# A change to a kernel

A Trainium2 kernel in raw Bass. Each change is traced through the code before it is run; then its result is given, and at the end why.

## The inputs

From the reference program:

~~~python
D_MODEL = 1024
BATCH = 1
SEQ = 512
DEPTH = 2
N_MEM = 256
N_MIXERS = 2
N_A = (DEPTH + 1) // 2
N_B = DEPTH // 2
MIX_WIDTH = D_MODEL
MEM_HEADS = 4
MEM_HEAD_DIM = MIX_WIDTH // 4 // MEM_HEADS
MEM_WIDTH = MEM_HEADS * MEM_HEAD_DIM
MIXER_WIDTH = MIX_WIDTH - MEM_WIDTH
GLA_HEADS = 4
GLA_DV = MIXER_WIDTH // GLA_HEADS
GLA_DK = GLA_DV // 2
GLA_HK = GLA_HEADS * GLA_DK
GLA_GATE_RANK = 16
GLA_GATE_TAU = 16.0
GLA_CHUNK = 64
GLA_IN = 2 * GLA_HK + MIXER_WIDTH + GLA_GATE_RANK + MEM_WIDTH + MIX_WIDTH
DIL_GROUPS = ((128, 1), (512, 4), (2048, 16))
DIL_HEADS = 6
DIL_HEAD_DIM = MIXER_WIDTH // DIL_HEADS
DIL_IN = len(DIL_GROUPS) * 3 * MIXER_WIDTH + MEM_WIDTH + MIX_WIDTH
ROPE_THETA = 500000.0
ROPE_DIM = DIL_HEAD_DIM // 4
NORM_EPS = 1e-6
GRID_W = 64
CTX_LEN = 256
HEAD_DIM = 64
ROPE_THETA_2 = 10000.0
Q_BLOCK = 128
RMS_EPS = 1e-6
H_A = 8
NOPE_A = 64
ROPE_A = 32
V_A = 64
Q_LORA = 384
KV_LORA = 256
H_B = 8
KV_B = 2
G_B = H_B // KV_B
H_C = 16
WIN_R = 8
WIN_C = 16
def setup_inputs(seed=0):
    out = dict(first_inputs(seed))
    for name, value in second_inputs(seed + 1).items():
        if name != "x":
            out[name + "_2"] = value
    return out
def setup_inputs(seed=0):
    import zlib
    import numpy as np
    out = dict(_drawn_inputs(seed))
    spreads = {}
    factors = {'mem_norm_w': 8.0,
     'gla_norm_w': 3.603,
     'norm_mix_2': 3.303,
     'mla_q_norm_2': 8.0,
     'mla_kv_norm_2': 3.005,
     'gqa_q_norm_2': 8.0,
     'gqa_k_norm_2': 7.578,
     'na_rpb_2': 6.588,
     'moe_b_rg_2': 5.02,
     'moe_b_re_2': 5.18}
    for name, (base, spread) in spreads.items():
        noise = np.random.default_rng([zlib.crc32(name.encode()), seed]).standard_normal(out[name].shape)
        drawn = base * np.exp(spread * noise) if base else spread * noise
        out[name] = __import__('jax').numpy.asarray(drawn.astype(out[name].dtype))
    for name, factor in factors.items():
        out[name] = (out[name] * factor).astype(out[name].dtype)
    return out
~~~

## The kernel

This version passes the check below. Parts that the changes do not touch are left out, as marked.

~~~python
from contextlib import ExitStack
import numpy as np
import concourse.bass as bass
from concourse import mybir
F32 = mybir.dt.float32
U32 = mybir.dt.uint32
ALU = mybir.AluOpType
ACT = mybir.ActivationFunctionType
AX = mybir.AxisListType.X
P = 128
D = 1024
KT = D // P
SEQ, CTX, NMEM = 512, 256, 256
LT, CT = SEQ // P, CTX // P
ALLT = SEQ + CTX
NT = LT + CT
EPS = 1e-6
NEG = -1.0e30
NEXP, DEXP = 32, 512
MAXJ = ALLT // P - 1
NBLK = NEXP + 2 * ALLT // P - 1
# ... lines 22 to 30 left out
    def up(self, key=None):
        s = self.counter
        s.count += 1
        self.count = s.count
        if key is not None:
            assert (self.stage, key) not in s.marks, (self.stage, s.name, key)
            s.marks[self.stage, key] = s.count
        return s.sem, s.unit
    def at(self, key):
        s = self.counter
        return s.sem, (1 if s.board.plan is None else s.board.plan[s.name][self.stage, key]) * s.unit
    def last(self):
        assert self.count > 0, (self.stage, self.counter.name)
        return self.counter.sem, self.count * self.counter.unit
# ... lines 45 to 47 left out
    def sig(self, full, unit=1):
        if full not in self.views:
# ... lines 50 to 59 left out
def shape_constants():
# ... lines 61 to 67 left out
    def block(ok):
# ... lines 69 to 74 left out
    half = 16
# ... lines 76 to 90 left out
    cb, sb = axial(64)
# ... lines 92 to 101 left out
    for kc in range(64):
        for cc in range(64):
            cs = min(max(cc - 8, 0), 48)
            for half_ in range(2):
                if cs <= kc < cs + 16:
                    pick[32 * half_ + kc - cc + 15, kc, 64 * half_ + cc] = 1
                else:
# ... lines 109 to 114 stand in the diff
    return c
def build(nc, A, out, plan):
    ctx = ExitStack()
    with ctx:
        board = Board(nc, ctx, plan)
        sig, dma = board.sig, board.dma
        T, S, V, G, Q = nc.tensor, nc.scalar, nc.vector, nc.gpsimd, nc.sync
        named = {}
        def sb(stack, name, shape, dt=F32):
            named[name] = named.get(name, -1) + 1
            name = f"{name}_{named[name]}" if named[name] else name
            return stack.enter_context(nc.sbuf_tensor(name, shape, dt))
        PS = ctx.enter_context(nc.psum_tensor("PS", [P, 8, 512], F32))
        PF = PS[:, :, :].rearrange("p b c -> p (b c)")
        X = sb(ctx, "X", [P, NT, D])
        hT = sb(ctx, "hT", [P, KT, ALLT])
        OT = sb(ctx, "OT", [P, NT, D])
        ident = sb(ctx, "ident", [P, P])
        ones = sb(ctx, "ones", [P, P])
        small = sb(ctx, "small", [P, 64])
# ... lines 135 to 139 left out
        h_dram = nc.dram_tensor("h_dram", [ALLT, D], F32, kind="Internal").ap()
        y_dram = nc.dram_tensor("y_dram", [NBLK * P, D], F32, kind="Internal").ap()
# ... lines 142 to 156 left out
        def mm_acc(out_ap, pairs):
            n = len(pairs)
            for j, (a, b) in enumerate(pairs):
                ins = T.matmul(out_ap, a, b, start=j == 0, stop=j == n - 1)
            return ins
        const_in, zeroed = dma("start_const"), dma("y_zeroed")
# ... lines 163 to 170 left out
        def setup():
            Q.dma_start(X[:, CT, :], A["x"][0][0:P, :]).then_inc(*lat_in.up())
            Q.dma_start(gn0, bcast(A["norm_w"][0], D)).then_inc(*gain_in.up("first0"))
            for n in range(1, LT):
                Q.dma_start(X[:, CT + n, :], A["x"][0][n * P:(n + 1) * P, :]).then_inc(
                    *lat_in.up("x" if n == LT - 1 else None))
            Q.dma_start(ident[:], A["c_ident"]).then_inc(*const_in.up("ident"))
            V.memset(eps_c[:], EPS).then_inc(*ready0.up())
            V.memset(ones[:], 1.0).then_inc(*ready0.up())
            V.memset(OT[:, 0, :], 0.0).then_inc(*ready0.up("zeros"))
        mem, gm, gn0 = WB[:, 0:2 * D].rearrange("p (t d) -> p t d", d=D), WB[:, 2 * D:3 * D], WB[:, 6 * D:7 * D]
        def later_loads():
            Q.dma_start(X[:, :CT, :], A["ctx_2"][0].rearrange("(t p) d -> p t d", p=P)).then_inc(*c_in.up())
            with nc.allow_non_contiguous_dma("two vectors as columns"):
                Q.dma_start(cv[:, :, 0], A["c_2"][0].rearrange("(t p) -> p t", p=P)).then_inc(*c_in.up())
                Q.dma_start(cv[:, :, 1], A["c_ctx_2"].rearrange("(t p) -> p t", p=P)).then_inc(*c_in.up("c"))
            Q.wait_ge(*ready0.at("zeros"))
            for b in range(NEXP, NBLK):
                Q.dma_start(y_dram[b * P:(b + 1) * P, :], OT[:, 0, :]).then_inc(*zeroed.up())
        f_sumsq, f_rstd, f_rows = sig("first.sumsq"), sig("first.rstd"), sig("first.normed")
        f_turned, f_copied_v, f_copied_s = sig("first.turned"), sig("first.copied_v"), sig("first.copied_s")
        class FirstNorm:
            def __init__(self, name, tiles, gain, rows, dst, banks, at_small, loaded):
                self.name, self.tiles, self.gain, self.rows, self.dst = name, tiles, gain, rows, dst
                self.banks, self.at, self.loaded = banks, at_small, loaded
            def scalar(self):
                n, a = len(self.tiles), self.at
                for w in self.loaded:
                    S.wait_ge(*w)
                if self.name == "x":
                    S.wait_ge(*ready0.at("zeros"))
                for j in range(n):
                    S.activation(OT[:, a + j + 1 if a == 0 else 5, :], self.tiles[j], ACT.Square,
                                 accum_out=small[:, a + j:a + j + 1]).then_inc(*f_sumsq.up())
# ... lines 205 to 208 left out
                S.activation(small[:, 8 + a:8 + a + n], small[:, 8 + a:8 + a + n], ACT.Exp, scale=-0.5).then_inc(
# ... lines 210 to 245 left out
        class Attention:
# ... lines 247 to 312 left out
            def copy_out(self, u, x, mine):
                gs = self.groups(u)
                for i, g0, m, by_v in gs:
                    if by_v != mine:
                        continue
                    e, copy, done = (V, V.tensor_copy, self.PT_v) if mine else (S, S.copy, self.PT_s)
# ... lines 319 to 346 left out
        def unit_order(items, per_item, steps, turn_first):
            total = items * per_item
            order = [[f for _, f in steps(0)]]
# ... lines 350 to 375 left out
        def memory_attention(layer, more_loads):
            name = f"memory{layer}"
            UNITS = 2 * LT
            with ExitStack() as st:
# ... lines 380 to 394 left out
                order = [("project", 0), ("score", 0), ("score", 1), ("project", 1)]
# ... lines 396 to 505 left out
        def gate_project_norm(name, w_out, wg, tiles, last=None):
            nt = LT
            with ExitStack() as st:
                wo = sb(st, "wo", [P, KT, D])
                sg = [sb(st, f"sg{n}", [P, 512]) for n in range(2)]
                gains = [sb(st, f"gn{n}", [P, D]) for n in range(3 if last else 1)]
                wo_got, gains_in = dma("out.wo"), dma("out.gains_in")
                gate_mm, gate_silu, gated = sig("out.gate_mm"), sig("out.gate_silu"), sig("out.gated")
                turned, copied_v, copied_s = sig("out.turned"), sig("out.copied_v"), sig("out.copied_s")
                out_mm, added = sig("out.proj_mm"), sig("out.added")
                sumsq, rstd, normed = sig("out.sumsq"), sig("out.rstd"), sig("out.normed")
# ... lines 517 to 937 left out
        def dilated():
            H, AW = 6, 256
            BLK, NC = AW // P, 6 * D // AW
            with ExitStack() as st:
# ... lines 942 to 948 left out
                SHARED = (7, 5)
# ... lines 950 to 1198 left out
        def mixer_ab():
            with ExitStack() as st:
                cq = [sb(st, f"cq{j}", [P, ALLT]) for j in range(3)]
                ckv = [sb(st, f"ckv{j}", [P, ALLT]) for j in range(2)]
                kr = sb(st, "kr", [96, ALLT])
# ... lines 1204 to 1212 left out
                kb = sb(st, "kb", [P, ALLT])
# ... lines 1214 to 1333 left out
                        def copy(i):
                            S.wait_ge(*p_mm.at(key_of[i]))
                            what, f = jobs_all[i]
                            if what == "part":
                                (nm, dst, r, c0, m), s = f
                                a, z = SPANS[s]
                                out_, in_ = dst[r, a:z], PS[r, bank(i), 0:z - a]
                            elif what == "vb":
                                out_, in_ = vb[:, f, :], PS[:, bank(i), 0:P]
                            else:
                                out_, in_ = va[:, f, :], PS[:, bank(i), :]
                            S.copy(out_, in_).then_inc(*p_got.up(key_of[i]))
# ... lines 1346 to 1413 left out
                with ExitStack() as sh:
# ... lines 1415 to 1457 left out
                    W_BANK = {f: 6 + i % 2 for i, f in enumerate(shared)}
# ... lines 1459 to 1650 left out
                    def vector():
                        for f in order:
                            what, a = f
                            if f in W_BANK:
                                W = PS[:, W_BANK[f], :]
# ... lines 1656 to 1689 left out
                            elif what == "turn":
# ... lines 1691 to 1694 left out
                                bank, blocks, _ = groups(x)[i]
# ... lines 1696 to 1717 left out
        class bias_builder:
# ... lines 1719 to 1729 left out
            def sync(self):
                half = self.half
# ... lines 1732 to 1741 left out
            def tensor(self, a, z):
                half = self.half
# ... lines 1744 to 1774 left out
        def neighbours(bias_t, spare):
            E = NH // 2
            with ExitStack() as st:
# ... lines 1778 to 1804 left out
                order = [("q", 0), ("k", (0, 0)), ("k", (0, 1))]
# ... lines 1806 to 1810 left out
                W_BANK = {f: 6 + n % 2 for n, f in enumerate(shared)}
# ... lines 1812 to 1826 left out
                def tensor():
                    for f in order:
                        what, a = f
                        if f in W_BANK:
                            W = PS[:, W_BANK[f], :]
# ... lines 1832 to 1896 left out
                def turned_copied_s(x, i):
                    bank, blocks, by_v = groups(x)[i]
# ... lines 1899 to 1983 left out
        def project_and_mix(layer, w_out, tiles, turned_in=None):
            n_t = len(tiles)
            src_T = turned_in if turned_in is not None else hT
# ... lines 1987 to 1995 stand in the diff
                ov_e = sb(st, "ov_e", [P, 16], U32)
                spare = sb(st, "spare", [P, 4, D])
                stw = ExitStack()
                shapes = ([P, KT, DEXP], [P, KT, DEXP], [P, DEXP // P, D])
                W = [[sb(stw, f"W{w}{n}", shapes[w]) for n in range(2)] for w in range(3)]
                aT = sb(stw, "e_aT", [P, DEXP])
                free = hT[:].rearrange("p k c -> p (k c)").rearrange("p (r d) -> p r d", d=D)
                xe, y = [free[:, j, :] for j in range(2)], [free[:, 2 + j, :] for j in range(2)]
                xT = free[:, 4, :].rearrange("p (k c) -> p k c", k=KT)
                sg = [free[:, 5, j * DEXP:(j + 1) * DEXP] for j in range(2)]
                def load_w(w, e, n, up):
                    order = "a (p t) m -> p (a t) m" if w < 2 else "a (t p) m -> p (a t) m"
                    Q.dma_start(W[w][n][:], dram[w][bass.ds(e, 1)].rearrange(order, p=P)).then_inc(*up)
                wo = [W[c][1] for c in range(2)]
                rg = [W[2][1][:, who, :] for who in range(2)]
                tmp = W[2][1][:, 2, :].rearrange("p (a b) -> p a b", a=2)
                mw = W[2][1][:, 3, :]
                mg, ms = [spare[:, who, :] for who in who_all], [spare[:, 2 + who, :] for who in who_all]
                wr = sb(stw, "wr", [P, KT, 36])
                br = sb(stw, "br", [P, 36])
                Lg = sb(stw, "L", [P, n_t, 36])
# ... lines 2017 to 2022 stand in the diff
                red, m0, m1, m2, pg, e2 = (tile(x, 1) for x in ("red", "m0", "m1", "m2", "pg", "e2"))
                oh4, c4 = tile("oh4", 4), tile("c4", 4)
                C, R = tile("C", 32), tile("R", 32)
                O = sb(stw, "r_o", [P, 2, n_t, 32])
                prod = sb(stw, "r_prod", [P, 2, n_t, 32])
                c32 = prod[:, 0]
# ... lines 2029 to 2032 left out
                w_got, g_got, m_got, r_in = [dma(f"out.w{c}") for c in range(2)], dma("out.row_gate"), dma("front.m_got"), dma("route_in")
                turned, copied_v, copied_s = sig("out.turned"), sig("out.copied_v"), sig("out.copied_s")
                out_mm, out_step, added = sig("out.proj_mm"), sig("out.mixed"), sig("out.added")
                sumsq, rstd, normed = sig("norm.sumsq"), sig("norm.rstd"), sig("norm.normed")
                n_turned, n_copied_v, n_copied_s = sig("front.n_turned"), sig("front.n_copied_v"), sig("front.n_copied_s")
                stored = [dma(f"norm.y{j}") for j in range(2)]
                step, r_mm, r_exp, gains_done = sig("route_step"), sig("route.gate_mm"), sig("route.gate_exp"), sig("mod.zero")
                x_in, y_out = [dma(f"moe.x{n}") for n in range(2)], [dma(f"moe.y{n}") for n in range(2)]
                r_idx, ov_in = dma("route_ids"), dma("route_over")
                name = f"front{L}"
                def sync():
                    for c in range(2):
                        Q.dma_start(wo[c][:], w_cols(w_out, 512 * c, 512)).then_inc(*w_got[c].up(name))
                    for who in who_all:
                        Q.dma_start(rg[who], bcast(mods[layer, who, 2 * D:3 * D], D)).then_inc(*g_got.up((name, who)))
                    for who in who_all:
                        Q.dma_start(ms[who], bcast(mods[layer, who, 3 * D:4 * D], D)).then_inc(*m_got.up())
# ... lines 2050 to 2064 stand in the diff
                        load_w(w, 0, 0, w_in[w][0].up((L, 0)))
                    for n in range(n_t):
                        Q.wait_ge(*normed.at((name, n)))
# ... lines 2068 to 2071 left out
                        Q.dma_start(h_dram[n * P:(n + 1) * P, :], hrow[n % 2][:]).then_inc(*stored[n % 2].up((name, n)))
# ... lines 2073 to 2080 left out
                def turn_normed(n):
                    T.wait_ge(*normed.at((name, n)))
# ... lines 2083 to 2096 left out
                def tensor():
# ... lines 2098 to 2121 left out
                    T.wait_ge(*step.at((L, "chosen")))
                    T.matmul(PS[:, 1, 0:32 * n_t], tri[:], C[:], start=True, stop=False)
                    for m in range(n_t - 1):
                        left = n_t - 1 - m
# ... lines 2126 to 2138 stand in the diff
                def scalar():
                    for n in range(n_t + 2):
                        if n < 2 and turned_in is None:
                            copy_turned(n)
                        if 2 <= n:
                            m = n - 2
                            S.wait_ge(*added.at((name, 2 * m + 1)))
                            S.activation(PF[:, 0:D] if turned_in is not None else OT[:, tiles[m], :], X[:, tiles[m], :], ACT.Square,
                                         accum_out=small[:, m:m + 1]).then_inc(*sumsq.up())
# ... lines 2148 to 2151 left out
                            S.activation(small[:, 8 + m:9 + m], small[:, 8 + m:9 + m], ACT.Exp, scale=-0.5).then_inc(
# ... lines 2153 to 2158 left out
                    S.wait_ge(*step.at((L, "group")))
                    S.activation(c4[:], c4[:], ACT.Exp).then_inc(*r_exp.up())
                    S.wait_ge(*step.at((L, "second")))
# ... lines 2162 to 2178 left out
                def residual(n):
                    tl = tiles[n]
                    for c in range(2):
# ... lines 2182 to 2188 left out
                        xs = X[:, tl, 512 * c:512 * c + 512]
                        V.tensor_tensor(xs, xs, tmp[:, c, :], ALU.add).then_inc(*added.up((name, x)))
                def norm(n):
                    who = 1 if tiles[n] < CT else 0
                    h = hrow[n % 2]
                    V.wait_ge(*rstd.at((name, n)))
# ... lines 2195 to 2204 stand in the diff
                    return method(*args).then_inc(*step.up())
                def keyed(key, method, *args):
                    V.wait_ge(*step.last())
                    return method(*args).then_inc(*step.up((L,) + key))
                def bc(ap, shape):
                    return ap.to_broadcast(shape)
# ... lines 2211 to 2218 left out
                def vector():
# ... lines 2220 to 2223 left out
                    for who in who_all:
                        V.scalar_tensor_tensor(mg[who], mg[who], 1.0, mw, ALU.add, ALU.mult).then_inc(
# ... lines 2226 to 2238 left out
                    V.wait_ge(*r_mm.at((L, "logits", n_t - 1)))
# ... lines 2240 to 2252 left out
                    V.wait_ge(*r_mm.at((L, "ranks")))
                    d(V.tensor_copy, R[:], PS[:, 1, 0:32 * n_t].rearrange("p (n m) -> p n m", m=32))
                    for c in range(2):
                        d(V.tensor_tensor, prod[:, c], O[:, c], R[:], ALU.mult)
                    d(V.tensor_reduce, rk[:], prod[:], AX, ALU.add)
                    for c in range(2):
                        d(V.tensor_tensor, prod[:, c], O[:, c], bc(idf[:, 0:n_t].unsqueeze(2), [P, n_t, 32]), ALU.mult)
                        for n in range(n_t):
                            if n == 0:
# ... lines 2262 to 2270 stand in the diff
                    d(V.reciprocal, pg[:], pg[:])
                    d(V.tensor_scalar, m0[:], e2[:], 1.0, None, ALU.add)
                    d(V.reciprocal, m0[:], m0[:])
                    d(V.tensor_tensor, wts[:, 0, 0:n_t], m0[:, :, 0], pg[:, :, 0], ALU.mult)
                    d(V.tensor_tensor, wts[:, 1, 0:n_t], wts[:, 0, 0:n_t], e2[:, :, 0], ALU.mult)
                    V.wait_ge(*r_mm.at((L, "counts")))
                    d(V.tensor_copy, cnt[:], PS[:, 5, 0:32])
                def late_counts():
                    d(V.tensor_scalar, nov[:], cnt[:], float(P), None, ALU.is_gt)
                    for j in range(2, MAXJ + 1):
                        d(V.scalar_tensor_tensor, nov[:], cnt[:], float(P * j), nov[:], ALU.is_gt, ALU.add)
                    d(V.tensor_tensor_scan, oend[:], ones[:, 0:32], nov[:], 0.0, ALU.mult, ALU.add)
# ... lines 2283 to 2289 stand in the diff
                    d(V.tensor_reduce, oo[:], prod[:], AX, ALU.add)
                def late_places():
                    d(V.tensor_scalar, jj[:], rk[:], float(P), None, ALU.is_ge)
                    for j in range(2, MAXJ + 1):
                        d(V.scalar_tensor_tensor, jj[:], rk[:], float(P * j), jj[:], ALU.is_ge, ALU.add)
                    d(V.tensor_tensor, bb[:], oo[:], jj[:], ALU.add)
# ... lines 2296 to 2304 left out
                    keyed(("places",), V.tensor_copy, posu[:], pos[:])
# ... lines 2306 to 2317 left out
                x_turned = sig("moe.turned")
                xT_v, xT_s = sig("moe.copied_v"), sig("moe.copied_s")
                gate_mm, up_mm, silued, acted = (sig("moe.gate_mm"), sig("moe_up_mm"), sig("moe.gate_silu"),
# ... lines 2321 to 2331 stand in the diff
                g2_in, m2_in = dma("moe.row_gate"), dma("mix.m2_in")
                def load_gates():
                    for who in who_all:
                        Q.dma_start(g2[who], bcast(mods[layer, who, 5 * D:6 * D], D)).then_inc(*g2_in.up((L, who)))
                    if last:
                        Q.dma_start(mg[0], bcast(A["norm_final_2"], D)).then_inc(*m2_in.up(L))
                    else:
                        for who in who_all:
                            Q.dma_start(ms[who], bcast(mods[1, who, 0:D], D)).then_inc(*m2_in.up())
                            Q.dma_start(mg[who], bcast(mods[1, who, D:2 * D], D)).then_inc(*m2_in.up())
                        Q.dma_start(hrow[1][:], bcast(A["norm_mix_2"][1], D)).then_inc(*m2_in.up(L))
                def turn_x(e):
                    T.wait_ge(*x_in[e % 2].at((L, e)))
# ... lines 2345 to 2353 stand in the diff
                        n = e % 2
                        if e < NEXP:
                            T.wait_ge(*xT_v.at((L, e)))
                            T.wait_ge(*xT_s.at((L, e)))
# ... lines 2358 to 2386 stand in the diff
                def scalar():
                    for e in range(NEXP + 2):
                        n = e % 2
                        if e < NEXP:
# ... lines 2391 to 2399 stand in the diff
                            S.copy(y[n][:, 512:1024], PS[:, Y[1], :]).then_inc(*y_s.up((L, e - 2)))
                        if e < NEXP:
# ... lines 2402 to 2413 stand in the diff
                        if e < NEXP:
# ... lines 2415 to 2432 stand in the diff
                            late_counts()
                        elif e == 2:
                            late_places()
                        elif e in (3, 4):
                            late_blocks(e - 3)
                def gpsimd():
                    G.wait_ge(*step.at((L, "idx")))
                    for j in range(2):
                        G.wait_ge(*stored[j].at((name, n_t - 2 + j)))
# ... lines 2442 to 2448 stand in the diff
                                G.wait_ge(*step.at((L, "places")))
# ... lines 2450 to 2470 stand in the diff
                                Q.dma_start(idx[:, NEXP:], table[layer].rearrange("(p b) a -> p (b a)", p=P)[:, NEXP:]
                                            ).then_inc(*ov_in.up(L))
                        if e == 8:
                            load_gates()
                    Q.wait_ge(*ov_in.at(L))
                    for n in range(2):
                        Q.wait_ge(*y_out[n].last())
# ... lines 2478 to 2488 left out
                def over_sync(i):
# ... lines 2490 to 2494 left out
                    Q.dma_start(y_dram[(NEXP + i) * P:(NEXP + i + 1) * P, :], y[0]).then_inc(*o_y.up(i))
                    Q.wait_ge(*o_y.at(i))
                def over_gpsimd(i):
                    gather(NEXP + i, 0, o_x.up(i))
                    G.wait_ge(*o_y.at(i))
                def over_tensor(i):
# ... lines 2501 to 2507 stand in the diff
                    for w in range(2):
                        ins = mm_acc(PS[:, 2 + w, :], [(xT[:, k, :], W[w][0][:, k, :]) for k in range(KT)])
                    ins.then_inc(*o_mm.up((i, "up")))
                    T.wait_ge(*o_act.at(i))
                    for j in range(4):
                        ins = T.transpose(PS[:, 0, j * P:(j + 1) * P], sg[0][:, j * P:(j + 1) * P], ident[:])
# ... lines 2514 to 2520 left out
                def over_scalar(i):
                    S.wait_ge(*o_mm.at((i, "up")))
                    S.activation(sg[0], PS[:, 2, :], ACT.Exp, scale=-1.0).then_inc(*o_exp.up(i))
                    S.wait_ge(*o_turned.at((i, "a")))
                    S.copy(aT[:], PS[:, 0, :]).then_inc(*o_aT.up(i))
                    S.wait_ge(*o_mm.at((i, "down")))
                    S.copy(y[0][:, 512:1024], PS[:, 7, :]).then_inc(*o_y_s.up(i))
                    S.wait_ge(*o_y.at(i))
                def over_vector(i):
                    V.wait_ge(*o_turned.at((i, "x")))
                    for b in range(2):
                        V.tensor_copy(xT[:, 4 * b:4 * b + 4, :], PS[:, b, :].rearrange("p (j c) -> p j c", j=4)).then_inc(
# ... lines 2533 to 2558 left out
                with ExitStack() as sc:
# ... lines 2560 to 2615 left out
                    def norm2(j):
                        who = 1 if tiles[j] < CT else 0
# ... lines 2618 to 2722 left out
~~~

## The check

Each version is built for the chip and then run in the instruction-level simulator with its race detector on. The run must end, and the outputs must be finite and agree with the reference within bounds. A version can fail by a data race, a semaphore race, a deadlock, NaN or inf, wrong values, a read of memory that it has not written, or a refusal by the build. The simulator fills memory that was never written with NaN and refuses most reads of bytes that still belong to an earlier tile. The race detector takes semaphore waits and drains, with what follows from them, as order. Queue order serves between TensorE's matmuls and transposes, except in the row-tile case below; on another engine it does not order a compute instruction's write after an earlier compute instruction's read, whatever the distance. It also counts as data races, when nothing orders them, two engines on one PSUM bank and 32-partition quadrant, reads included; two matmuls from different row tiles of one tiling mode into one bank and quadrant; and two Pool instructions in which different Q7 cores both read or both write the same 16 partitions, the cores being counted from each operand's start partition. A wait on an engine's compute instruction covers its earlier compute instructions. Most reads of SBUF or PSUM bytes last written under another tensor's name are refused, padding included.

## Change 1, to the kernel above

~~~diff
--- before.py
+++ after.py
@@ -109,6 +109,10 @@
                     pick[32 * half_ + 31, kc, 64 * half_ + cc] = 1
     c["na_pick"] = pick.reshape(64, 64 * P)
     c["before"] = (q < k).astype(np.float32)
+    order = (31 - np.arange(32) + 100000 * (np.arange(32) < 2)).astype(np.float32)
+    rb = np.zeros((P, 34), np.float32)
+    rb[:, 0:32], rb[0:32, 32], rb[64:, 33] = order[None, :], order, 1
+    c["route_bias"] = rb
     c["iota128"] = np.broadcast_to(np.arange(P, dtype=np.float32), (P, P)).copy()
     c["token_ids"] = (r[:, None] + P * np.arange(NT)[None, :]).astype(np.uint32)
     c["zero_table"] = np.zeros((P, NBLK), np.uint32)
@@ -1987,9 +1991,19 @@
             L = layer
             who_all = range(2 if 0 in tiles else 1)
             dram = [A[f"moe_w_{n}_2"][layer] for n in ("gate", "up", "down")]
+            HALF = P // 2
+            full = 2 + 2 * n_t * P // (HALF + 1)
+            n_small = NEXP - full
+            seq, big, small_ = [0, 1], list(range(2, full)), list(range(full, NEXP))
+            for i in range(NEXP - 2):
+                seq.append(small_.pop(0) if (i + 1) * n_small // (NEXP - 2) > i * n_small // (NEXP - 2) else big.pop(0))
+            def is_small(e):
+                return seq[e] >= full
             w_in = [[dma(f"moe.w{w}{n}") for n in range(2)] for w in range(3)]
             with ExitStack() as st:
                 idx = sb(st, "idx", [P, NBLK], U32)
+                idx2 = sb(st, "idx2", [P, NEXP], U32)
+                es = sb(st, "es", [1, NEXP], U32)
                 rows = sb(st, "rows", [P, 2, NT], U32)
                 wts = sb(st, "wts", [P, 2, NT])
                 n_ov = sb(st, "n_ov", [P, 1], U32)
@@ -2017,6 +2031,10 @@
                 io = sb(stw, "io", [P, P])
                 tri = sb(stw, "tri", [P, P])
                 ids = sb(stw, "ids", [P, NT], U32)
+                kb = sb(stw, "r_kb", [P, 34])
+                krow, perm, kcol, place_of = (sb(stw, f"r_{x}", [32, w]) for x, w in (("kr", 32), ("pm", 32), ("kc", 1), ("pi", 1)))
+                idxT = sb(stw, "r_it", [32, 2, P])
+                pi_row, idx2f = sb(stw, "r_pr", [P, 32]), sb(stw, "r_i2", [P, 32])
                 def tile(name, w, dt=F32):
                     return sb(stw, "r_" + name, [P, n_t, w], dt)
                 idf = sb(stw, "r_idf", [P, NT])
@@ -2050,15 +2068,16 @@
                         Q.dma_start(mg[who], bcast(mods[layer, who, 4 * D:5 * D], D)).then_inc(*m_got.up())
                     Q.dma_start(mw, bcast(A["norm_ffn_2"][layer], D)).then_inc(*m_got.up(name))
                     with nc.allow_non_contiguous_dma("router weights"):
-                        Q.dma_start(wr[:, :, 0:4], A["moe_w_rg_2"][layer].rearrange("(t p) m -> p t m", p=P)).then_inc(
+                        Q.dma_start(wr[:, :, 0:4], A["moe_w_rg_2"][layer].rearrange("(p t) m -> p t m", p=P)).then_inc(
                             *r_in.up())
-                        Q.dma_start(wr[:, :, 4:36], A["moe_w_re_2"][layer].rearrange("(t p) m -> p t m", p=P)).then_inc(
+                        Q.dma_start(wr[:, :, 4:36], A["moe_w_re_2"][layer].rearrange("(p t) m -> p t m", p=P)).then_inc(
                             *r_in.up())
                     Q.dma_start(br[:, 0:4], bcast(A["moe_b_rg_2"][layer], 4)).then_inc(*r_in.up())
                     Q.dma_start(br[:, 4:36], bcast(A["moe_b_re_2"][layer], 32)).then_inc(*r_in.up())
                     Q.dma_start(io[:], A["c_iota128"]).then_inc(*r_in.up())
                     Q.dma_start(tri[:], A["c_before"]).then_inc(*r_in.up())
                     Q.dma_start(ids[:], A["c_token_ids"]).then_inc(*r_in.up())
+                    Q.dma_start(kb[:], A["c_route_bias"]).then_inc(*r_in.up())
                     Q.dma_start(table[layer].rearrange("(p b) a -> p (b a)", p=P), A["c_zero_table"]).then_inc(
                         *r_in.up((L, "all")))
                     for w in range(3):
@@ -2126,13 +2145,22 @@
                         ins = T.matmul(PS[:, 1, (m + 1) * 32:n_t * 32], ones[:],
                                        C[:, m:m + 1, :].to_broadcast([P, left, 32]), start=False, stop=m == n_t - 2)
                     ins.then_inc(*r_mm.up((L, "ranks")))
-                    mm_acc(PS[:, 5, 0:32], [(ones[:], C[:, m, :]) for m in range(n_t)]).then_inc(*r_mm.up((L, "counts")))
+                    mm_acc(PS[:, 5, 0:32], [(ones[:], C[:, m, :]) for m in range(n_t)])
+                    mm_acc(PS[0:32, 5, 32:34], [(C[:, m, :], ones[:, 0:2]) for m in range(n_t)]).then_inc(
+                        *r_mm.up((L, "counts")))
                     for c in range(2):
                         for n in range(n_t):
                             T.wait_ge(*step.at((L, "place", c, n)))
-                            ins = T.matmul(PS[:, 3, 0:32], place(c, n), prod[:, c, n, :], start=c + n == 0,
+                            ins = T.matmul(PS[0:32, 3, 0:P], prod[:, c, n, :], place(c, n), start=c + n == 0,
                                            stop=c == 1 and n == n_t - 1)
                     ins.then_inc(*r_mm.up((L, "tokens")))
+                    T.wait_ge(*step.at((L, "by_expert")))
+                    T.matmul(PS[:, 5, 160:192], idxT[:, 0, :], perm[:], start=True, stop=True).then_inc(*r_mm.up((L, "ordered")))
+                    T.wait_ge(*step.at((L, "twice")))
+                    T.matmul(PS[:, 5, 64:96], idxT[:, 1, :], perm[:], start=True, stop=True)
+                    T.matmul(PS[0:1, 5, 96:128], idf[0:32, 0:1], perm[:], start=True, stop=True)
+                    T.matmul(PS[:, 5, 128:160], place_of[:].to_broadcast([32, P]), ident[0:32, 0:32], start=True,
+                             stop=True).then_inc(*r_mm.up((L, "places")))
                 def place(c, n):
                     x = c * n_t + n
                     return OT[:, x // 8, (x % 8) * P:(x % 8 + 1) * P]
@@ -2195,10 +2223,13 @@
                     if n >= 2:
                         V.wait_ge(*n_turned.at((name, n - 2, 1)))
                         V.wait_ge(*stored[n % 2].at((name, n - 2)))
-                    V.scalar_tensor_tensor(h[:], X[:, tiles[n], :], small[:, 8 + n:9 + n], mg[who], ALU.mult,
+                    h = h.rearrange("s (t p) -> s t p", p=P)
+                    V.scalar_tensor_tensor(h, by_part(X[:, tiles[n], :]), small[:, 8 + n:9 + n], by_part(mg[who]), ALU.mult,
                                            ALU.mult).then_inc(*normed.up())
                     V.wait_ge(*normed.last())
-                    V.tensor_tensor(h[:], h[:], ms[who], ALU.add).then_inc(*normed.up((name, n)))
+                    V.tensor_tensor(h, h, by_part(ms[who]), ALU.add).then_inc(*normed.up((name, n)))
+                def by_part(row):
+                    return row.rearrange("s (p t) -> s t p", t=KT)
                 def d(method, *args):
                     if step.count:
                         V.wait_ge(*step.last())
@@ -2262,9 +2293,26 @@
                                 V.wait_ge(*step.last())
                             V.tensor_scalar(place(c, n), io[:], rk[:, c, n:n + 1], None, ALU.is_equal).then_inc(
                                 *step.up((L, "place", c, n)))
+                    V.wait_ge(*r_mm.at((L, "counts")))
+                    d(V.scalar_tensor_tensor, krow[:], PS[0:32, 5, 0:32], 32.0, kb[0:32, 0:32], ALU.mult, ALU.add)
+                    d(V.scalar_tensor_tensor, kcol[:], PS[0:32, 5, 32:33], 32.0, kb[0:32, 32:33], ALU.mult, ALU.add)
+                    d(V.tensor_scalar, krow[:], krow[:], kcol[:], None, ALU.is_gt)
+                    d(V.tensor_reduce, place_of[:], krow[:], AX, ALU.add)
+                    d(V.tensor_scalar, perm[:], io[0:32, 0:32], place_of[:], None, ALU.is_equal)
                     keyed(("second",), V.tensor_tensor, e2[:], m2[:], m1[:], ALU.subtract)
                     V.wait_ge(*r_mm.at((L, "tokens")))
-                    keyed(("idx",), V.tensor_copy, idx[:, 0:NEXP], PS[:, 3, 0:32])
+                    keyed(("by_expert",), V.tensor_copy, idxT[:, 0, :], PS[0:32, 3, 0:P])
+                    for half in range(2):
+                        V.wait_ge(*step.last())
+                        V.tensor_copy(idxT[:, 1, half * HALF:(half + 1) * HALF], PS[0:32, 3, 0:HALF]).then_inc(
+                            *step.up((L, "twice") if half else None))
+                    V.wait_ge(*r_mm.at((L, "ordered")))
+                    keyed(("idx",), V.tensor_copy, idx[:, 0:NEXP], PS[:, 5, 160:192])
+                    V.wait_ge(*r_mm.at((L, "places")))
+                    keyed(("es",), V.tensor_copy, es[:], PS[0:1, 5, 96:128])
+                    d(V.tensor_scalar, idx2f[:], PS[:, 5, 64:96], 2.0, kb[:, 33:34], ALU.mult, ALU.add)
+                    keyed(("idx2",), V.tensor_copy, idx2[:], idx2f[:])
+                    d(V.tensor_copy, pi_row[:], PS[:, 5, 128:160])
                 def late_weights():
                     V.wait_ge(*r_exp.at((L, "second")))
                     d(V.tensor_reduce, pg[:, :, 0], c4[:], AX, ALU.add)
@@ -2283,7 +2331,7 @@
                     d(V.tensor_tensor, ost[:], oend[:], nov[:], ALU.subtract)
                     d(V.tensor_copy, n_ov[:], oend[:, 31:32])
                     for c in range(2):
-                        d(V.tensor_tensor, prod[:, c], O[:, c], bc(io[:, 0:32].unsqueeze(1), [P, n_t, 32]), ALU.mult)
+                        d(V.tensor_tensor, prod[:, c], O[:, c], bc(pi_row[:].unsqueeze(1), [P, n_t, 32]), ALU.mult)
                     d(V.tensor_reduce, ee[:], prod[:], AX, ALU.add)
                     for c in range(2):
                         d(V.tensor_tensor, prod[:, c], O[:, c], bc(ost[:].unsqueeze(1), [P, n_t, 32]), ALU.mult)
@@ -2321,11 +2369,17 @@
                                                  sig("moe.gated"))
                 a_turned, aT_got, down_mm = sig("moe_a_turned"), sig("moe_aT"), sig("moe.proj_mm")
                 y_v, y_s = sig("moe_y_v"), sig("moe_y_s")
-                def x3(n):
-                    return xe[n].rearrange("s (p t) -> s p t", t=KT)
+                h_halves = h_dram.rearrange("r (b c) -> (r b) c", b=2)
                 def gather(block, n, up):
                     G.indirect_dma_start(xe[n], None, h_dram,
                                          bass.IndirectOffsetOnAxis(ap=idx[:, block:block + 1], axis=0)).then_inc(*up)
+                def gather_small(block, n, up):
+                    G.indirect_dma_start(xe[n][:, 0:D // 2], None, h_halves,
+                                         bass.IndirectOffsetOnAxis(ap=idx2[:, block:block + 1], axis=0)).then_inc(*up)
+                def x_small(t):
+                    return xT[:, t % 4, t // 4 * HALF:(t // 4 + 1) * HALF]
+                def a_small(j):
+                    return aT[:, j % 2 * P + j // 2 * HALF:j % 2 * P + (j // 2 + 1) * HALF]
                 GATE, UP, AT, XT, Y = 2, 3, 4, (0, 1), (6, 7)
                 last = layer == 1
                 g2 = [OT[:, who, :] for who in who_all]
@@ -2345,9 +2399,19 @@
                     for b in range(2):
                         if e:
                             T.wait_ge(*(xT_s if b else xT_v).at((L, e - 1)))
-                        for j in range(4):
-                            ins = T.transpose(PS[:, XT[b], j * P:(j + 1) * P], x3(e % 2)[:, :, 4 * b + j], ident[:])
+                        m = 2 if is_small(e) else 4
+                        for j in range(m):
+                            ins = T.transpose(PS[:, XT[b], j * P:(j + 1) * P],
+                                              xe[e % 2][:, (m * b + j) * P:(m * b + j + 1) * P], ident[:])
                         ins.then_inc(*x_turned.up((L, e, b)))
+                def into_experts(e, w, bank):
+                    if not is_small(e):
+                        return mm_acc(PS[:, bank, :], [(xT[:, k, :], W[w][e % 2][:, k, :]) for k in range(KT)])
+                    for k in range(KT):
+                        for b in range(2):
+                            ins = T.matmul(PS[HALF * b:HALF * b + HALF, bank, 0:DEXP // 2], x_small(k),
+                                           W[w][e % 2][:, k, b * DEXP // 2:(b + 1) * DEXP // 2], start=k == 0, stop=k == KT - 1)
+                    return ins
                 def tensor():
                     turn_x(0)
                     for e in range(NEXP + 1):
@@ -2358,29 +2422,35 @@
                             T.wait_ge(*w_in[0][n].at((L, e)))
                             if e:
                                 T.wait_ge(*silued.at((L, e - 1)))
-                            mm_acc(PS[:, GATE, :], [(xT[:, k, :], W[0][n][:, k, :]) for k in range(KT)]).then_inc(
-                                *gate_mm.up((L, e)))
+                            into_experts(e, 0, GATE).then_inc(*gate_mm.up((L, e)))
                         if e:
                             T.wait_ge(*acted.at((L, e - 1)))
                             if e >= 2:
                                 T.wait_ge(*aT_got.at((L, e - 2)))
-                            for j in range(4):
+                            for j in range(2 if is_small(e - 1) else 4):
                                 ins = T.transpose(PS[:, AT, j * P:(j + 1) * P], sg[1 - n][:, j * P:(j + 1) * P], ident[:])
                             ins.then_inc(*a_turned.up((L, e - 1)))
                         if e < NEXP:
                             T.wait_ge(*w_in[1][n].at((L, e)))
                             if e:
                                 T.wait_ge(*acted.at((L, e - 1)))
-                            mm_acc(PS[:, UP, :], [(xT[:, k, :], W[1][n][:, k, :]) for k in range(KT)]).then_inc(
-                                *up_mm.up((L, e)))
+                            into_experts(e, 1, UP).then_inc(*up_mm.up((L, e)))
                         if e + 1 < NEXP:
                             turn_x(e + 1)
                         if e:
                             T.wait_ge(*aT_got.at((L, e - 1)))
                             T.wait_ge(*w_in[2][1 - n].at((L, e - 1)))
                             for c in range(2):
-                                if e >= 2:
+                                if e >= 2 and not (c and is_small(e - 2)):
                                     T.wait_ge(*(y_s if c else y_v).at((L, e - 2)))
+                            if is_small(e - 1):
+                                for j in range(4):
+                                    for c in range(2):
+                                        ins = T.matmul(PS[HALF * c:HALF * c + HALF, Y[0], :], a_small(j),
+                                                       W[2][1 - n][:, j, c * 512:c * 512 + 512], start=j == 0, stop=j == 3)
+                                ins.then_inc(*down_mm.up((L, e - 1, 1)))
+                                continue
+                            for c in range(2):
                                 mm_acc(PS[:, Y[c], :], [(aT[:, j * P:(j + 1) * P],
                                                          W[2][1 - n][:, j, c * 512:c * 512 + 512])
                                                         for j in range(4)]).then_inc(*down_mm.up((L, e - 1, c)))
@@ -2391,9 +2461,10 @@
                             S.wait_ge(*x_turned.at((L, e, 1)))
                             if e:
                                 S.wait_ge(*up_mm.at((L, e - 1)))
-                            S.copy(xT[:, 4:8, :], PS[:, XT[1], :].rearrange("p (j c) -> p j c", j=4)).then_inc(
+                            m = 2 if is_small(e) else 4
+                            S.copy(xT[:, m:2 * m, :], PS[:, XT[1], 0:m * P].rearrange("p (j c) -> p j c", j=m)).then_inc(
                                 *xT_s.up((L, e)))
-                        if e >= 2:
+                        if e >= 2 and not is_small(e - 2):
                             S.wait_ge(*down_mm.at((L, e - 2, 1)))
                             if e >= 4:
                                 S.wait_ge(*y_out[n].at((L, e - 4)))
@@ -2402,12 +2473,14 @@
                             S.wait_ge(*gate_mm.at((L, e)))
                             if e >= 2:
                                 S.wait_ge(*a_turned.at((L, e - 2)))
-                            S.activation(sg[n], PS[:, GATE, :], ACT.Silu).then_inc(*silued.up((L, e)))
+                            wd = DEXP // 2 if is_small(e) else DEXP
+                            S.activation(sg[n][:, 0:wd], PS[:, GATE, 0:wd], ACT.Silu).then_inc(*silued.up((L, e)))
                         if 1 <= e <= NEXP:
                             S.wait_ge(*a_turned.at((L, e - 1)))
                             if e >= 2:
                                 S.wait_ge(*down_mm.at((L, e - 2, 1)))
-                            S.copy(aT[:], PS[:, AT, :]).then_inc(*aT_got.up((L, e - 1)))
+                            wd = DEXP // 2 if is_small(e - 1) else DEXP
+                            S.copy(aT[:, 0:wd], PS[:, AT, 0:wd]).then_inc(*aT_got.up((L, e - 1)))
                 def vector():
                     for e in range(NEXP + 2):
                         n = e % 2
@@ -2415,18 +2488,20 @@
                             V.wait_ge(*x_turned.at((L, e, 0)))
                             if e:
                                 V.wait_ge(*up_mm.at((L, e - 1)))
-                            V.tensor_copy(xT[:, 0:4, :], PS[:, XT[0], :].rearrange("p (j c) -> p j c", j=4)).then_inc(
+                            m = 2 if is_small(e) else 4
+                            V.tensor_copy(xT[:, 0:m, :], PS[:, XT[0], 0:m * P].rearrange("p (j c) -> p j c", j=m)).then_inc(
                                 *xT_v.up((L, e)))
                         if e >= 2:
-                            V.wait_ge(*down_mm.at((L, e - 2, 0)))
+                            V.wait_ge(*down_mm.at((L, e - 2, 1 if is_small(e - 2) else 0)))
                             if e >= 4:
                                 V.wait_ge(*y_out[n].at((L, e - 4)))
                             V.tensor_copy(y[n][:, 0:512], PS[:, Y[0], :]).then_inc(*y_v.up((L, e - 2)))
                         if e < NEXP:
-                            v = sg[n]
+                            wd = DEXP // 2 if is_small(e) else DEXP
+                            v = sg[n][:, 0:wd]
                             V.wait_ge(*silued.at((L, e)))
                             V.wait_ge(*up_mm.at((L, e)))
-                            V.tensor_tensor(v, v, PS[:, UP, :], ALU.mult).then_inc(*acted.up((L, e)))
+                            V.tensor_tensor(v, v, PS[:, UP, 0:wd], ALU.mult).then_inc(*acted.up((L, e)))
                         if e == 0:
                             late_weights()
                         elif e == 1:
@@ -2442,7 +2517,11 @@
                     for e in range(NEXP):
                         if e >= 2:
                             G.wait_ge(*x_turned.at((L, e - 2, 1)))
-                        gather(e, e % 2, x_in[e % 2].up((L, e)))
+                        if is_small(e):
+                            G.wait_ge(*step.at((L, "idx2")))
+                            gather_small(seq[e], e % 2, x_in[e % 2].up((L, e)))
+                        else:
+                            gather(seq[e], e % 2, x_in[e % 2].up((L, e)))
                         if 6 <= e < 6 + 2 * n_t:
                             c, n = divmod(e - 6, n_t)
                             if e == 6:
@@ -2450,21 +2529,33 @@
                             G.indirect_dma_start(table[layer],
                                                  bass.IndirectOffsetOnAxis(ap=posu[:, c, n:n + 1], axis=0),
                                                  ids[:, n:n + 1], None).then_inc(*r_idx.up((L, c, n)))
+                def store(e):
+                    n, r = e % 2, seq[e] * P
+                    Q.wait_ge(*y_v.at((L, e)))
+                    if is_small(e):
+                        for c in range(2):
+                            Q.dma_start(y_dram[r:r + HALF, c * 512:(c + 1) * 512], y[n][HALF * c:HALF * c + HALF, 0:512]).then_inc(
+                                *y_out[n].up((L, e) if c else None))
+                    else:
+                        Q.wait_ge(*y_s.at((L, e)))
+                        Q.dma_start(y_dram[r:r + P, :], y[n]).then_inc(*y_out[n].up((L, e)))
                 def sync():
+                    Q.wait_ge(*step.at((L, "es")))
+                    expert = {}
                     for e in range(NEXP + 1):
                         n = e % 2
                         if e + 2 < NEXP:
+                            s = seq[e + 2]
+                            expert[e + 2] = Q.value_load(es[0:1, s:s + 1], min_val=0, max_val=NEXP - 1)
                             Q.wait_ge(*gate_mm.at((L, e)))
-                            load_w(0, e + 2, n, w_in[0][n].up((L, e + 2)))
+                            load_w(0, expert[e + 2], n, w_in[0][n].up((L, e + 2)))
                             Q.wait_ge(*up_mm.at((L, e)))
-                            load_w(1, e + 2, n, w_in[1][n].up((L, e + 2)))
+                            load_w(1, expert[e + 2], n, w_in[1][n].up((L, e + 2)))
                         if e:
                             if e + 1 < NEXP:
                                 Q.wait_ge(*down_mm.at((L, e - 1, 1)))
-                                load_w(2, e + 1, 1 - n, w_in[2][1 - n].up((L, e + 1)))
-                            Q.wait_ge(*y_v.at((L, e - 1)))
-                            Q.wait_ge(*y_s.at((L, e - 1)))
-                            Q.dma_start(y_dram[(e - 1) * P:e * P, :], y[1 - n]).then_inc(*y_out[1 - n].up((L, e - 1)))
+                                load_w(2, expert[e + 1], 1 - n, w_in[2][1 - n].up((L, e + 1)))
+                            store(e - 1)
                         if e == 22:
                             Q.wait_ge(*r_idx.at((L, 1, n_t - 1)))
                             with nc.allow_non_contiguous_dma("a few columns of the table"):
@@ -2501,7 +2592,7 @@
                     T.wait_ge(*o_x.at(i))
                     for b in range(2):
                         for j in range(4):
-                            ins = T.transpose(PS[:, b, j * P:(j + 1) * P], x3(0)[:, :, 4 * b + j], ident[:])
+                            ins = T.transpose(PS[:, b, j * P:(j + 1) * P], xe[0][:, (4 * b + j) * P:(4 * b + j + 1) * P], ident[:])
                     ins.then_inc(*o_turned.up((i, "x")))
                     T.wait_ge(*o_copied.at(i))
                     T.wait_ge(*o_w.at(i))
~~~

### Trace

1. Hunks in order.
- Constants: `route_bias` `[128, 34]`, holding sort keys and a 64-partition flag.
- `full`, `seq`, `is_small`; new tiles `idx2`, `es`, `kb`, `krow`, `perm`, `kcol`, `place_of`, `idxT`, `pi_row`, `idx2f`.
- Router weights go to `(p t)` order, and `kb` is loaded.
- TensorE router tail: counts and keys in bank 5, tokens transposed in bank 3, then four matmuls in bank 5 columns 64:192.
- `norm` writes permuted rows.
- VectorE router: sort, `by_expert`, `twice`, `idx`, `es`, `idx2`, `pi_row`.
- `late_places` data uses `pi_row`.
- Expert loop: small gathers, half-width transposes, matmuls, copies, stores and dynamic weights; the overflow transpose follows the new row order.

2. Sizes. Layer 0 has n_t = 6: `full` = 2 + 1536//65 = 25, so 7 are small. Layer 1 has n_t = 4: 2 + 1024//65 = 17, so 15 are small. Could a small place hold more than 64 tokens? Place 25 would need 24 experts of at least 65 tokens, that is 1560 > 1536; for layer 1, 16·65 = 1040 > 1024. The bound holds.

3. Feature order. `h` stores X column p·8+t at column t·128+p. `wr[:, k, :]` now holds row p·8+k, and weights 0 and 1 load with `(p t)`. The contiguous transpose of block t gives feature p·8+t, which matches. `hrow[...]`'s declaration is left out; the `rearrange` on it is taken to work.

4. Small gather. `h_halves` row 2r holds t 0..3 and row 2r+1 holds t 4..7. `idx2` = 2·token + flag, with the flag 1 from partition 64. Block j transposed holds t=j in columns 0:64 and t=j+4 in 64:128. `x_small(5)` is `xT[:, 1, 64:128]`, correct. With m = 2 the copies fill `xT` 0:2 and 2:4, exactly what is read.

5. Small matmuls. Gate output b=0 lands in partitions 0:64 and b=1 in 64:128 of bank 2. Does the second `start` clear the first's bits? The Trainium skill's page on PSUM puts the zero region at the bank times the quadrants written; these quadrants are disjoint. `a_small(3)` = `aT[:, 192:256]`, feature 384+p, matching `W[2]` block 3. Both results sit in bank 6 and `store` writes them as the two column halves. Closed.

6. Is Y bank 7 safe when a small item sits between large ones? Take items e-3 large, e-2 small, e-1 large. At iteration e-1 TensorE waits on `y_s` of e-3 before item e-2; at iteration e it skips only `y_s` of e-2, which does not exist. The earlier wait covers bank 7. For `y_out[n]`, two increments precede the keyed value, and the next store on that slot follows a `y_v` whose copy waited for it. Closed.

7. Router bank 5, first part. The count groups finish before `counts` is signalled. VectorE waits on it, reads columns 0:32 and 32:33 into `krow` and `kcol`, and only later signals `by_expert`. TensorE waits on `by_expert` before writing columns 160:192. The write is ordered after those reads.

8. Router bank 5, second part. Does anything keep the next matmuls off the `idx` read? TensorE runs:
`T.wait_ge(*step.at((L, "by_expert")))`, matmul to `PS[:, 5, 160:192]` incrementing `ordered`, `T.wait_ge(*step.at((L, "twice")))`, then matmuls to `PS[:, 5, 64:96]`, `PS[0:1, 5, 96:128]` and `PS[:, 5, 128:160]`, incrementing `places`.
VectorE runs: `by_expert` copy from bank 3, two copies from bank 3 ending at `twice`, `V.wait_ge(*r_mm.at((L, "ordered")))`, then `keyed(("idx",), V.tensor_copy, idx[:, 0:NEXP], PS[:, 5, 160:192])`, then the wait for `places`.

9. Number the step values: let `by_expert` be s. The two halves are s+1 and s+2, with `twice` at s+2. `idx` is s+3. TensorE waits only for s+2 before the three matmuls, while the `idx` copy starts after s+2 and after `ordered`. The matmul to columns 64:96 therefore needs nothing from the s+3 copy, and the copy needs nothing from that matmul. Both cover all four quadrants of bank 5. Columns differ, but the same skill page says that a TensorE write and a VectorE read in one bank and quadrant collide even at disjoint columns. No other wait stands between them on either queue. They are unordered on every schedule, in both layers.

10. Is a later pair covered? `es`, `idx2f` and `pi_row` read bank 5 after `places`, and the late counts copy reads there too; nothing printed writes bank 5 again in the expert loop. Only the `idx` copy is exposed.

11. Static experts. `order` adds 100000 to both experts 0 and 1, and the key is 32·count + 31 − e + 100000. With count 5 for expert 0 and 6 for expert 1 the keys are 100191 and 100222, so expert 1 takes place 0. Yet the printed early load is `load_w(w, 0, 0, ...)`, expert 0 for item 0, and item 0 gathers column `seq[0]` = 0. Tokens of expert 1 would then meet expert 0's weights. This depends on the counts, which the lines do not give: possible wrong values.

12. `value_load` of `es` follows the `es` step; `idx2` has its own wait on GpSimd. Neither adds a fault.

13. Weighing: the bank-5 overlap of the `idx` copy with the matmuls after `twice` needs no particular data and is met in the router of the first layer. The exchange of experts 0 and 1 is data-dependent and would show only in the outputs. The forecast is a PSUM bank data race.

Verdict before the run: it fails with a data race (chance of passing: 5 in 100).

### Result

The version failed with a data race.

~~~text
PsumBankConflict: PSUM bank conflict (core 0): DVE READ(PS) and the earlier PE WRITE(PS) both use PSUM bank 5, partitions 0-31, and nothing orders them: the earlier instruction is PE instruction #4684 and engine DVE is only synchronized with PE instructions through #4681.
Prior Instruction I-10117 :  PE Matmult out=[dt.float32@PS_set+2688:[[4096, 128], [1, 32]]] in=[dt.float32@ident_set:[[128, 32], [1, 32]], dt.float32@r_pi_set:[[1, 32], [0, 128]]] start_tensor_calc=True stop_tensor_calc=True tile_size=(32, 128) tile_position=(0, 0)  update:S[s_gate_mm]++1
Current Instruction I-10387 : DVE TensorCopy wait:S[s_route_step]>=57 out=[dt.uint32@idx_set:[[43, 128], [1, 32]]] in=[dt.float32@PS_set+2720:[[4096, 128], [1, 32]]]  update:S[s_route_step]++1
~~~

## Trying a fix

Steps 8 and 9 found it: PE #4684 is the `place_of` matmul at bank 5 column 128, against the DVE copy into `idx` from column 160, synchronized only through #4681. The wait must name `idx`. Step 11's exchange of experts 0 and 1 is also mended, in `order`.

~~~diff
--- before.py
+++ after.py
@@ -110,5 +110,5 @@
     c["na_pick"] = pick.reshape(64, 64 * P)
     c["before"] = (q < k).astype(np.float32)
-    order = (31 - np.arange(32) + 100000 * (np.arange(32) < 2)).astype(np.float32)
+    order = (31 - np.arange(32) + 100000 * np.maximum(2 - np.arange(32), 0)).astype(np.float32)
     rb = np.zeros((P, 34), np.float32)
     rb[:, 0:32], rb[0:32, 32], rb[64:, 33] = order[None, :], order, 1
@@ -2157,5 +2157,5 @@
                     T.wait_ge(*step.at((L, "by_expert")))
                     T.matmul(PS[:, 5, 160:192], idxT[:, 0, :], perm[:], start=True, stop=True).then_inc(*r_mm.up((L, "ordered")))
-                    T.wait_ge(*step.at((L, "twice")))
+                    T.wait_ge(*step.at((L, "idx")))
                     T.matmul(PS[:, 5, 64:96], idxT[:, 1, :], perm[:], start=True, stop=True)
                     T.matmul(PS[0:1, 5, 96:128], idf[0:32, 0:1], perm[:], start=True, stop=True)
~~~

The `idx` step follows both `twice` copies and needs only `ordered`, which TensorE signals before this wait, so all three later matmuls are ordered and no cycle arises. Expert 0 now outranks expert 1 by 100000, above the largest count term, 32·768 = 24576, and float32 holds every key exactly. The remaining risk is a fault in the expert loop that the early stop hid, such as a semaphore race or wrong values. Chance of passing: 82 in 100.

The patched version passed the check.

The run confirms that waiting for `idx` ends the conflict and shows no second fault; it was not run on a chip. The fault is cured: the three matmuls now come after the `idx` copy. As far as the printed lines show, moving the `ordered` result to bank 1, whose copy into `R` precedes `by_expert`, would also end the conflict with the wait left at `twice`. The `order` hunk was not tested alone, and the early load of item 1's weights is in left-out lines, so it is not proven.

## Why change 1 failed

The deciding rule stands in the check and in the Trainium skill's page on PSUM: two engines may not touch one bank and quadrant at once, whatever the columns. Before the change `idx` was copied from bank 3, and no later router matmul wrote that bank.

The page says such a collision raises `PSUM_COLLISION` and mostly gives the reader wrong data, here token indices. A chip would be harmed whenever the accesses overlap; not run.

The trace in hindsight. Step 9 decided it.

Step 1 is false in "`late_places` data uses `pi_row`": the changed line is in `late_counts`. It is also false in "counts and keys in bank 5": both groups there hold counts, in columns 0:32 and 32:34, and VectorE forms the keys in `krow` and `kcol`.

Step 11's fault is real in the code: whenever expert 1 has more tokens than expert 0, it takes place 0, while item 0 still loads expert 0's weights. The patched version lacks it: `100000 * np.maximum(2 - np.arange(32), 0)` gives expert 0 200000 and expert 1 100000. The failing run stopped at the conflict, and the patched run held both hunks, so no run shows whether these inputs meet that fault.

Step 3 rested on the left-out declaration of `hrow`.

To carry over. When a change packs several small matmul results into one PSUM bank and signals one early, check that every later matmul into the same bank and 32-partition quadrant is ordered before or after the read of the early result, because disjoint columns do not separate two engines.
